# A change to a kernel

A Trainium2 kernel in raw Bass. Each change is traced through the code before it is run; then its result is given, and at the end why.

## The inputs

From the reference program:

~~~python
D_MODEL = 1024
BATCH = 1
SEQ = 256
DEPTH = 2
N_MIXERS = 2
HEAD_DIM = 64
FOX_HEADS = D_MODEL // HEAD_DIM
DIL_HEADS = D_MODEL // HEAD_DIM
DIL_CONFIGS = ((128, 1), (512, 4), (2048, 16))
N_DIL_GROUPS = len(DIL_CONFIGS)
ROPE_THETA = 500000.0
ROPE_DIM = HEAD_DIM // 4
D_FF = 2816
Q_BLOCK = 128
EPS = 1e-6
MACARON_WEIGHT = 0.5
N_SUBLAYERS = 3
N_FOX_LAYERS = (DEPTH + 1) // 2
N_DIL_LAYERS = DEPTH // 2
FOX_IN = 3 * FOX_HEADS * HEAD_DIM + FOX_HEADS
DIL_IN = N_DIL_GROUPS * 3 * DIL_HEADS * HEAD_DIM
D_MIX = D_MODEL
C_CONV = D_MIX // 4
NSA_HEADS = 4
C_NSA = NSA_HEADS * HEAD_DIM
C_SGU = D_MIX // 4
C_POOL = D_MIX // 4
CONV_K = 31
CMP_LEN = 32
CMP_STRIDE = 16
SEL_LEN = 64
SEL_TOPK = 16
WINDOW = 512
SGU_CHUNK = 128
SGU_GROUPS = 4
POOL_WINDOWS = (2, 4, 8, 16)
FFN_DIM = 2816
FFN_CONV_K = 3
ROPE_THETA_2 = 10000.0
RMS_EPS = 1e-6
LN_EPS = 1e-5
NEG_INF = -1e30
FORCE_SCORE = 1e6
N_IN = 2 * C_CONV + C_NSA + 6 * HEAD_DIM + 3 * NSA_HEADS + 2 * C_SGU + C_POOL
def setup_inputs(seed=0):
    out = dict(first_inputs(seed))
    for name, value in second_inputs(seed + 1).items():
        if name != "x":
            out[name + "_2"] = value
    return out
def setup_inputs(seed=0):
    import zlib
    import numpy as np
    out = dict(_drawn_inputs(seed))
    spreads = {}
    factors = {'mod_b': 3.858,
     'norm_g': 5.755,
     'fox_q_g': 8.0,
     'fox_k_g': 8.0,
     'dil_q_g': 8.0,
     'dil_k_g': 8.0,
     'conv_dw_b_2': 90.253,
     'conv_ln_b_2': 200.0,
     'nsa_pe_k_2': 64.0,
     'nsa_pe_v_2': 20.953,
     'sgu_ln_g_2': 24.744,
     'sgu_ln_b_2': 64.0,
     'norm_mix_pre_2': 5.233,
     'norm_mix_post_2': 6.956,
     'norm_ffn_pre_2': 4.793,
     'norm_ffn_post_2': 6.844,
     'conv_ln_g_2': 64.0,
     'nsa_ck_w1_2': 8.0,
     'nsa_ck_w2_2': 8.0,
     'nsa_cv_w1_2': 3.291,
     'sgu_b_2': 8.0,
     'pool_scale_2': 8.0,
     'ffn_conv_b_2': 8.0}
    for name, (base, spread) in spreads.items():
        noise = np.random.default_rng([zlib.crc32(name.encode()), seed]).standard_normal(out[name].shape)
        drawn = base * np.exp(spread * noise) if base else spread * noise
        out[name] = __import__('jax').numpy.asarray(drawn.astype(out[name].dtype))
    for name, factor in factors.items():
        out[name] = (out[name] * factor).astype(out[name].dtype)
    return out
~~~

## The kernel

This version passes the check below. Parts that the changes do not touch are left out, as marked.

~~~python
from contextlib import ExitStack
import numpy as np
import concourse.bass as bass
from concourse import mybir
F32 = mybir.dt.float32
F32R = mybir.dt.float32r
I32 = mybir.dt.int32
ALU = mybir.AluOpType
ACT = mybir.ActivationFunctionType
AX = mybir.AxisListType
P = 128
T = 256
NT = T // P
D = 1024
KC = D // P
# ... lines 16 to 21 left out
STEP = 4096
HALF, QUARTER = STEP // 2, STEP // 4
# ... lines 24 to 29 stand in the diff
MODQ = 18
FIRST = 4
# ... lines 32 to 43 left out
CMP_LEN, CMP_STRIDE = 32, 16
# ... lines 45 to 51 left out
PHASES = [("ffn0", UPQ + DOWNQ), ("fox", 4 * 6), ("fox_out", 8), ("ffn1", UPQ + DOWNQ),
          ("ffn2", UPQ + DOWNQ), ("dil", 4 * 6 * GROUPS), ("dil_out", 8), ("ffn3", UPQ + DOWNQ),
          ("mix0", 16), ("mix0_out", 8), ("ffn4", UPQ + DOWNQ),
          ("mix1", 16), ("mix1_out", 8), ("ffn5", UPQ + DOWNQ)]
BASE, QUARTERS = {}, 0
for _name, _n in PHASES:
    BASE[_name] = QUARTERS
    QUARTERS += _n
HALVES = QUARTERS // 2
NORM_AT = [BASE[n] for n, _ in PHASES if not n.endswith("_out")]
POOL_Q = [BASE[_f] + 4 * _j + 5 for _f in ("ffn4", "ffn5") for _j in range(UPS)]
UP_BANKS = (0, 2)
MIX_BANKS = (0, 2, 4, 0)
DOWN_BANK = 2
MIX_CHUNKS = (6, 7, 4, 5, 2, 3, 0, 1)
# ... lines 67 to 90 left out
KONST, NKONST = {}, 0
# ... lines 92 to 101 left out
class Tick:
# ... lines 103 to 107 left out
    def settle(self, back=0):
        v = self.n - back
        self.eng.wait_ge(self.sem, v if self.it is None else self.it * self.per + v)
# ... lines 111 to 115 left out
def build(nc, a, out):
    ctx = ExitStack()
    with ctx:
# ... lines 119 to 135 left out
        ring_lo = over("ring_lo", slab_at["ring"], [P, SLOTS, HALF], F32R)
        w_hi = over("w_hi", slab_at["w_hi"], [P, SPLITS, QUARTER], F32R)
# ... lines 138 to 165 left out
        warm = sb("warm", [P, 1])
        ps = ctx.enter_context(nc.psum_tensor("ps", [P, 8, 512], F32))
# ... lines 168 to 171 left out
        eps_col, ln_eps_col = [konst[:, KONST[n]:KONST[n] + 1] for n in ("eps", "ln_eps")]
# ... lines 173 to 224 left out
        slot_full = [sem(f"slot_full{i}") for i in range(SLOTS)]
        w_hi_ready, w_lo_ready, w_lo_pool = sem("w_hi_ready"), sem("w_lo_ready"), sem("w_lo_pool")
        part_done = sem("part_done")
        quarter_done = sem("quarter_done")
# ... lines 229 to 233 left out
        col_sum, col_ready = sem("col_sum"), sem("col_ready")
        gate_sum, gate_ready = sem("gate_sum"), sem("gate_ready")
        cact_ready = sem("cact_ready")
        dve_tick, act_tick, pool_tick = sem("dve_tick"), sem("act_tick"), sem("pool_tick")
# ... lines 238 to 256 left out
        mu_sum, cd_ready, csq_ready, var_sum, cn_ready, conv_hi, conv_out = [sem(n) for n in ("mu_sum", "cd_ready", "csq_ready", "var_sum", "cn_ready", "conv_hi", "conv_out")]
# ... lines 258 to 265 left out
        def _(sp):
# ... lines 267 to 277 left out
            with sp.Fori(1, whole) as i:
                for r in range(SLOTS):
                    sp.wait_ge(quarter_done, i * (2 * SLOTS) + 2 * (r - SLOTS + 1))
                    sp.dma_start(ring[:, r, :], a["stream"][i * SLOTS + r, :, :]).then_inc(slot_full[r], 16)
            for h in range(whole * SLOTS, HALVES):
                sp.wait_ge(quarter_done, 2 * (h - SLOTS + 1))
                sp.dma_start(ring[:, h % SLOTS, :], a["stream"][h, :, :]).then_inc(slot_full[h % SLOTS], 16)
# ... lines 285 to 289 left out
        def _(pool):
# ... lines 291 to 297 left out
            def split(f):
                q0 = BASE[f"ffn{f}"] + 5
                def step(j, it):
                    q = q0 + 4 * j
                    pool.wait_ge(w_hi_ready, val(it, q + 1, TURNQ))
                    slot, cs = (q // 2) % SLOTS, slice((q % 2) * QUARTER, (q % 2 + 1) * QUARTER)
                    nc.gpsimd.tensor_tensor(ring_lo[:, slot, cs], ring[:, slot, cs], w_hi[:, q % SPLITS, :], ALU.subtract).then_inc(w_lo_pool, 1)
                for j in range(PEEL):
                    step(j, None)
                with pool.Fori(0, TURNS) as it:
                    for r in range(RING):
                        step(PEEL + r, it)
# ... lines 310 to 321 left out
            def mod_load(q, r):
                pool.dma_start(mring[:, r, :], a["mod"][q, :, r * QUARTER:(r + 1) * QUARTER]).then_inc(mod_in[r], 16)
# ... lines 324 to 358 left out
        def _(pe):
# ... lines 360 to 366 left out
            def quarter(q, it, per, lhs, out_of, first, last, ends=False):
                low_part(q, it, per)
                slot, half, buf = (q // 2) % SLOTS, (q % 2) * QUARTER, q % SPLITS
                order = [(i, tt) for tt in range(NT) for i in range(2)] if ends else [(i, tt) for i in range(2) for tt in range(NT)]
                for n, (i, tt) in enumerate(order):
                    hi = w_hi[:, buf, i * 512:(i + 1) * 512]
                    lo = ring_lo[:, slot, half + i * 512:half + (i + 1) * 512]
                    x_hi, x_lo = lhs(i, tt)
                    dst = out_of(i, tt)
                    nc.tensor.matmul(dst, x_lo, hi, start=first(i), stop=False)
                    nc.tensor.matmul(dst, x_hi, lo, start=False, stop=False)
                    mm = nc.tensor.matmul(dst, x_hi, hi, start=False, stop=last(i))
                    if ends and n in (1, 2):
                        mm.then_inc(part_done, 1)
                mm.then_inc(quarter_done, 1)
            def up(q, bank, it=None, per=0, fresh=None, after=None):
                for r in range(4):
                    if fresh is not None:
# ... lines 385 to 388 left out
                    quarter(q + r, it, per, lhs, lambda i, tt: ps[:, bank + tt, :],
                            lambda i: r == 0 and i == 0, lambda i: r == 3 and i == 1)
                    if after is not None:
                        after(r)
            def up_turned(q, bank, it, per, fresh):
                for r in range(4):
                    if fresh is not None:
                        pe.wait_ge(fresh[0], fresh[1] + r + 1)
                    low_part(q + r, it, per)
                    slot, half, buf = ((q + r) // 2) % SLOTS, ((q + r) % 2) * QUARTER, (q + r) % SPLITS
                    for i in range(2):
                        for b in range(4):
                            o = i * 512 + b * P
                            hi, lo = w_hi[:, buf, o:o + P], ring_lo[:, slot, half + o:half + o + P]
                            x_hi, x_lo = h_hi[:, 2 * r + i, :], h_lo[:, 2 * r + i, :]
                            dst = ps[:, bank + b // 2, (b % 2) * T:(b % 2 + 1) * T]
                            nc.tensor.matmul(dst, hi, x_lo, start=(r == 0 and i == 0 and b % 2 == 0), stop=False)
                            nc.tensor.matmul(dst, hi, x_hi, start=False, stop=False)
                            mm = nc.tensor.matmul(dst, lo, x_hi, start=False, stop=(r == 3 and i == 1 and b % 2 == 1))
                    mm.then_inc(quarter_done, 1)
            def down(q, kk, count, parts, bank):
# ... lines 410 to 433 stand in the diff
                o = kk * T + tt * P
                return hid_hi[:, o:o + P], hid_lo[:, o:o + P]
            def norm(m):
                def turn(c, tt):
                    return nc.tensor.transpose(ps[:, 4 + c // 2, (c % 2) * T + tt * P:(c % 2) * T + (tt + 1) * P],
                                               xn[:, tt, c * P:(c + 1) * P], ident)
                pe.wait_ge(xn_ready, 2 * m + 1)
                if m > 0:
                    pe.wait_ge(x_ready, 2 * m)
                for c in range(KC):
                    turn(c, 0)
                pe.wait_ge(xn_ready, 2 * m + 2)
                for c in range(KC):
                    mm = turn(c, 1)
                    if c % 2 == 1:
                        mm.then_inc(norm_T, 1)
            def mod_cols(layer, subs, bank=0):
# ... lines 451 to 453 left out
                for s in subs:
                    for kind in range(2):
                        for c in range(KC):
# ... lines 457 to 459 left out
                            at = (s * 2 + kind) * KC + c
                            mm = nc.tensor.matmul(ps[:, bank, at:at + 1], accs[:, o:o + P], ones[:, 0:1], start=True, stop=True)
                mm.then_inc(col_sum, 1)
            def gates(layer, s, bank=6):
                pe.wait_ge(mod_used, 4 * (MODQ * layer + 6 * s + 6 - FIRST))
                for half in range(2):
                        g = 6 * layer + 2 * s + half
                        if g >= 2:
                            pe.wait_ge(gate_ready, g - 1)
                        o = (MODQ * layer + 6 * s + 4 + half) % ACCS * 512
                        nc.tensor.matmul(ps[:, bank + half, :], ones, accs[:, o:o + 512], start=True, stop=True).then_inc(gate_sum, 1)
            def ffn(f, conv, m):
                q0 = BASE[f"ffn{f}"]
                v0 = UPS * (f - 4) if conv else UPS * f
                def step(j, it):
                    if v0 + j >= RING or it is not None:
# ... lines 476 to 484 left out
                for kk in range(DOWNQ):
                    if kk % 2 == 0:
# ... lines 487 to 493 stand in the diff
                def turn_qk(z, it):
                    pe.wait_ge(qn_ready, val(it, z + 1, 4))
# ... lines 496 to 512 left out
            def fox():
                def logits():
                    pe.wait_ge(norm_lo, 4 * 2)
                    pe.wait_ge(wf_ready, 1)
                    for k in range(KC):
# ... lines 518 to 520 left out
                        mm = nc.tensor.matmul(out, wf_hi[:, k, :], h_hi[:, k, :], start=False, stop=(k == KC - 1))
# ... lines 522 to 546 left out
                def scores(p, turned):
                    pe.wait_ge(qk_copied, turned)
# ... lines 549 to 671 left out
            def attention_out(name, a_0, k):
# ... lines 673 to 677 left out
                            mm = nc.tensor.transpose(ps[:, b, cc * T + tt * P:cc * T + (tt + 1) * P], xn[:, tt, c * P:(c + 1) * P], ident)
                    mm.then_inc(o_T, 1)
# ... lines 680 to 686 stand in the diff
                q0 = BASE[f"mix{l}"]
                bA, bC, bD = MIX_BANKS[0:3]
                def part(j, r, bank):
# ... lines 690 to 694 left out
                    quarter(q0 + 4 * j + r, None, 0, lhs, lambda i, tt: ps[:, bank + tt, :],
# ... lines 696 to 703 left out
                def turn_qk(group, bank):
                    for n in range(4):
                        b = 4 * group + n
                        for tt in range(NT):
# ... lines 708 to 715 left out
                            mm = nc.tensor.transpose(ps[0:HD, bank + n // 2, o:o + P], src, ident)
                    mm.then_inc(q_T, 1)
                def pooled():
                    pe.wait_ge(mix_in, 48 + 32 * l)
                    for g in range(4):
                        o = KONST2["pool"] + g * (T + P)
                        h0 = (g % 2) * HD
                        dst = ps[h0:h0 + HD, 7, (g // 2) * T:(g // 2) * T + T]
                        nc.tensor.matmul(dst, dv[:, 0, g * HD:(g + 1) * HD], k2[:, o:o + T], start=True, stop=False)
                        mm = nc.tensor.matmul(dst[:, P:T], dv[:, 1, g * HD:(g + 1) * HD], k2[:, o + T:o + T + P], start=False, stop=True)
# ... lines 726 to 803 left out
                def out_chunk(kk):
                    down(BASE[f"mix{l}_out"], kk, KC, lambda k, tt: h_parts(MIX_CHUNKS[k], tt), DOWN_BANK)
# ... lines 806 to 841 left out
                out_chunk(0)
                values(0)
                turn_probs(1)
                out_chunk(1)
# ... lines 846 to 852 left out
                out_chunk(2)
# ... lines 854 to 859 left out
                out_chunk(3)
                turn_heads()
                pe.wait_ge(csq_ready, l + 1)
                for c in range(2):
                    mm = nc.tensor.matmul(ps[:, 6, T:2 * T], mean, csq[:, c, :], start=(c == 0), stop=(c == 1))
# ... lines 865 to 874 stand in the diff
            mod_cols(0, [0])
            ffn(0, False, 0)
            mod_cols(0, [1])
            norm(1)
            fox()
            mod_cols(0, [2], 6)
            norm(2)
            ffn(1, False, 2)
            mod_cols(1, [0])
            norm(3)
            ffn(2, False, 3)
            mod_cols(1, [1, 2])
            norm(4)
            qkv(BASE["dil"], 4, 2, GROUPS, 4)
            attention(GROUPS, HEADS, 4 + 4 * GROUPS, 2 + 2 * GROUPS, dil_bufs)
            attention_out("dil_out", HEADS, 1)
            norm(5)
            ffn(3, False, 5)
            for l in range(LAYERS):
                norm(6 + 2 * l)
                mixer(l)
                norm(7 + 2 * l)
                ffn(4 + l, True, 7 + 2 * l)
        @block.scalar
        def _(act):
            tick = Tick(act, act_tick)
            def split(first, end, it=None, per=0):
                for q in range(first, min(end, QUARTERS)):
                    half = q // 2
                    if q % 2 == 0 or q == first:
                        act.wait_ge(slot_full[half % SLOTS], val(it, 16 * (half // SLOTS + 1), 16 * (per // (2 * SLOTS))))
                    if q >= SPLITS:
                        act.wait_ge(quarter_done, val(it, q - SPLITS + 1, per))
                    nc.scalar.activation(w_hi[:, q % SPLITS, :], ring[:, half % SLOTS, (q % 2) * QUARTER:(q % 2 + 1) * QUARTER],
                                         ACT.Copy).then_inc(w_hi_ready, 1)
            def split_step(q, it=None, per=0):
                split(q + LEAD, q + LEAD + 4, it, per)
            def norm(m):
                nc.scalar.activation(warm[:, :], eps_col, ACT.Sqrt)
                for tt in range(NT):
                    if m > 0 and tt == 1:
                        act.wait_ge(x_half, m)
                        tick.mark(nc.scalar.activation(xn[:, 1, 0:512], x[:, 1, 0:512], ACT.Square, scale=D ** -0.5, accum_out=ms[:, 1:2]))
                        tick.settle()
                        tick.mark(nc.scalar.activation(ms[:, 4:5], ms[:, 1:2], ACT.Identity, bias=eps_col))
                        act.wait_ge(x_ready, 2 * m)
                        tick.mark(nc.scalar.activation(xn[:, 1, 512:D], x[:, 1, 512:D], ACT.Square, scale=D ** -0.5, accum_out=ms[:, 5:6]))
                        tick.settle()
                        nc.scalar.activation(rms[:, 1:2], ms[:, 5:6], ACT.Sqrt, bias=ms[:, 4:5]).then_inc(ms_ready, 1)
                        continue
                    if m > 0:
                        act.wait_ge(x_ready, 2 * (m - 1) + tt + 1)
                    tick.mark(nc.scalar.activation(xn[:, tt, :], x[:, tt, :], ACT.Square, scale=D ** -0.5, accum_out=ms[:, tt:tt + 1]))
# ... lines 928 to 933 stand in the diff
                    act.wait_ge(norm_T, 4 * m + b + 1)
                    for c in (2 * b, 2 * b + 1):
# ... lines 936 to 943 left out
                    if m > 0 and b == 1:
                        split(NORM_AT[m] + LEAD - 1, NORM_AT[m] + LEAD)
            def down_split(f):
                q0 = BASE[f"ffn{f}"] + UPQ
                turned = q0 + DOWNQ // 2 - 1 + SPLITS
                split(q0 + LEAD, turned)
                keep_hi(f, UPS - 1, None)
                if f == 2:
                    split(turned, turned + 6)
                    act.wait_ge(ang_ready, 1)
# ... lines 954 to 960 stand in the diff
                nc.scalar.activation(hid_hi[:, bass.ds(o, 512)], wb[:, half:half + 512], ACT.Copy).then_inc(hid_hi_ready, 1)
            def ffn(f):
                q0 = BASE[f"ffn{f}"]
                def step(j, it):
                    u, b = UPS * f + j, UP_BANKS[j % 2]
                    split_step(q0 + 4 * j, it, TURNQ)
                    act.wait_ge(quarter_done, val(it, q0 + 4 * j + 4, TURNQ))
# ... lines 968 to 977 left out
            def ffn_conv(f):
                q0, v0 = BASE[f"ffn{f}"], UPS * (f - 4)
# ... lines 980 to 989 left out
                split(q0 + LEAD, q0 + 4)
                for j in range(PEEL + RING):
                    step(j, None)
                with act.Fori(1, TURNS) as it:
# ... lines 994 to 1000 stand in the diff
                        return c if it is None else it * per + c
                    def copy_qk(z, j):
                        act.wait_ge(qk_T, at(z + 1, 4))
                        buf = bufs["qT"] if j < 2 else bufs["kT"]
                        o = at((j % 2) * 1024, PAIRS * T)
                        nc.scalar.activation(buf[:, bass.ds(o, 1024)], psf[:, 6 * 512:8 * 512], ACT.Copy).then_inc(qk_copied, 1)
                    for j in range(6):
                        split_step(q0 + 4 * j, it, 24)
                        act.wait_ge(quarter_done, at(q0 + 4 * j + 4, 24))
                        b = UP_BANKS[j % 2]
                        if j < 4:
# ... lines 1012 to 1014 left out
                            nc.scalar.activation(rs16[:, :], ss16[:, :], ACT.Sqrt, bias=eps_col).then_inc(rs_ready, 1)
# ... lines 1016 to 1024 left out
            def fox():
                def squares(z):
                    b = UP_BANKS[FOX_STEPS.index(("qk", z)) % 2]
                    act.wait_ge(quarter_done, BASE["fox"] + FOX_END["qk", z] + 1)
# ... lines 1029 to 1032 left out
                def roots(z):
                    act.wait_ge(ss_ready, z + 1)
                    nc.scalar.activation(rs16[:, :], ss16[:, :], ACT.Sqrt, bias=eps_col).then_inc(rs_ready, 1)
                def keep_v(i):
                    b = UP_BANKS[FOX_STEPS.index(("v", i)) % 2]
                    act.wait_ge(quarter_done, BASE["fox"] + FOX_END["v", i] + 1)
# ... lines 1039 to 1058 left out
                def keep_out(i, c0, c1, bank):
                    act.wait_ge(o_T, i + 1)
                    nc.scalar.activation(h_hi[:, c0:c1, :].rearrange("p c t -> p (c t)"), ps[:, bank, 0:(c1 - c0) * T], ACT.Copy).then_inc(oT_hi, 1)
                for n in range(33):
                    w = n - 1
                    if n < 31:
                        split(BASE["fox"] + n + LEAD, BASE["fox"] + n + LEAD + 1)
# ... lines 1066 to 1085 left out
            def attention(G, a_0, bufs):
# ... lines 1087 to 1090 left out
                for h in range(HEADS + 1):
                    if h < HEADS:
# ... lines 1093 to 1095 left out
                        for i, (lo, hi) in enumerate(((0, S1), (S1, SW))):
                            ins = nc.scalar.activation(prob[h % 2][:, lo:hi], s[:, lo:hi], ACT.Exp, scale=-1.0,
# ... lines 1098 to 1103 left out
                        nc.scalar.activation(probT[(h - 1) % 2][:, 512:1024], psf[:, 2048:2560], ACT.Copy).then_inc(pT_act, 1)
            def attention_out(k, name):
# ... lines 1106 to 1112 stand in the diff
                segs = [(0, T), (T, 2 * T), (NS1, NS1 + P), (NS1 + P, NS1 + 2 * P),
                        (NS1 + 2 * P, NS1 + 2 * P + NCMP), (NS1 + 2 * P + NCMP, NS1 + NS0)]
                def exps(h):
# ... lines 1116 to 1119 left out
                    for k, (lo, hi) in enumerate(segs):
                        ins = nc.scalar.activation(nsaP[h % 2][:, lo:hi], nsaS[h % 2][:, lo:hi], ACT.Exp, scale=-1.0,
                                                   bias=nmax[:, h % 2, k:k + 1], accum_out=lsum[:, h % 4, k:k + 1])
                    ins.then_inc(nexp_ready, 1)
                def weighed(h):
# ... lines 1125 to 1127 left out
                    for k, (lo, hi) in enumerate(segs):
                        pr = nsaP[h % 2][:, lo:hi]
# ... lines 1130 to 1132 left out
                act.wait_ge(quarter_done, q0 + 4)
# ... lines 1134 to 1138 left out
                act.wait_ge(quarter_done, q0 + 8)
# ... lines 1140 to 1148 left out
                act.wait_ge(quarter_done, q0 + 12)
# ... lines 1150 to 1163 left out
                act.wait_ge(quarter_done, q0 + 16)
# ... lines 1165 to 1172 left out
                nc.scalar.activation(lnv[:, 4:6], lnv[:, 0:4].rearrange("p (t w) -> p t w", t=NT)[:, :, 1], ACT.Sqrt, bias=ln_eps_col).then_inc(zstd_ready, 1)
# ... lines 1174 to 1187 left out
                nc.scalar.activation(wb[:, 0:T], ps[:, 6, T:2 * T], ACT.Sqrt, bias=ln_eps_col).then_inc(cstd_ready, 1)
                split(q0 + 22, q0 + 23)
                act.wait_ge(cn_ready, l + 1)
                for c in range(2):
                    g, b = COLS["conv_g"] + 2 * l + c, COLS["conv_lb"] + 2 * l + c
# ... lines 1193 to 1201 stand in the diff
                nc.scalar.activation(rms[:, 2:3], ms[:, 2:3], ACT.Sqrt, bias=eps_col).then_inc(yms_ready, 1)
                o += D
                act.wait_ge(part_done, 2 * (6 + k) + 2)
                tick.mark(nc.scalar.activation(xn[:, 1, 0:512], psf[:, o:o + 512], ACT.Square, scale=D ** -0.5, accum_out=ms[:, 3:4]))
                tick.settle()
                tick.mark(nc.scalar.activation(ms[:, 6:7], ms[:, 3:4], ACT.Identity, bias=eps_col))
                act.wait_ge(quarter_done, end)
                tick.mark(nc.scalar.activation(xn[:, 1, 512:D], psf[:, o + 512:o + D], ACT.Square, scale=D ** -0.5, accum_out=ms[:, 7:8]))
                tick.settle()
                nc.scalar.activation(rms[:, 3:4], ms[:, 7:8], ACT.Sqrt, bias=ms[:, 6:7]).then_inc(yms_ready, 1)
# ... lines 1212 to 1215 left out
            nc.scalar.activation(cact[:, :], cols[:, COLS["c"]:COLS["c"] + KC], ACT.Silu).then_inc(cact_ready, 1)
            act.wait_ge(x_in, 16 * 2)
            act.wait_ge(konst_in, 16 * 3)
            norm(0)
# ... lines 1220 to 1222 left out
            split(2, LEAD)
            ffn(0)
            norm(1)
            norm_parts(1)
            fox()
            norm(2)
            norm_parts(2)
            ffn(1)
            norm(3)
            norm_parts(3)
            ffn(2)
            norm(4)
            norm_parts(4)
            qkv(BASE["dil"], 4, 2, dil_bufs, GROUPS)
            split(BASE["dil_out"] + LEAD, BASE["dil_out"] + 4)
            attention(GROUPS, HEADS, dil_bufs)
            attention_out(1, "dil_out")
            norm(5)
            norm_parts(5)
            ffn(3)
            for l in range(LAYERS):
                norm(6 + 2 * l)
                norm_parts(6 + 2 * l)
                mixer(l)
                post_norm(BASE[f"mix{l}_out"] + 8, 2 * l, DOWN_BANK)
                norm(7 + 2 * l)
                norm_parts(7 + 2 * l)
                ffn_conv(4 + l)
                post_norm(BASE[f"ffn{4 + l}"] + UPQ + DOWNQ, 2 * l + 1, DOWN_BANK)
        @block.vector
        def _(dve):
# ... lines 1254 to 1257 left out
            def split(first, end, it=None, per=0):
                for q in range(first, min(end, QUARTERS)):
                    if q in POOL_Q:
                        continue
                    dve.wait_ge(w_hi_ready, val(it, q + 1, per))
                    slot, cs = (q // 2) % SLOTS, slice((q % 2) * QUARTER, (q % 2 + 1) * QUARTER)
                    v.tensor_tensor(ring_lo[:, slot, cs], ring[:, slot, cs], w_hi[:, q % SPLITS, :], ALU.subtract).then_inc(w_lo_ready, 1)
            def split_step(q, it=None, per=0):
                split(q + LEAD, q + LEAD + 4, it, per)
            def norm(m):
                for tt in range(NT):
                    dve.wait_ge(ms_ready, 2 * m + tt + 1)
                    tick.mark(v.reciprocal(rstd[:, tt:tt + 1], rms[:, tt:tt + 1]))
# ... lines 1271 to 1276 stand in the diff
                        src = ps[:, 4 + b, (c % 2) * T:(c % 2 + 1) * T]
                        if m < 6:
# ... lines 1279 to 1287 left out
                    if m > 0 and b == 1:
                        split(NORM_AT[m] + LEAD - 1, NORM_AT[m] + LEAD)
            def mod_begin(first, end):
                for q in range(first, end):
                    dve.wait_ge(first_in[q], 16 * len(mod_first[q]))
                    dst = accs[:, q * 512:(q + 1) * 512]
                    for k in range(KC):
# ... lines 1295 to 1298 left out
                        if k == 0:
                            tick.mark(v.tensor_scalar(dst, src, c, None, ALU.mult))
                            continue
                        tick.settle()
                        ins = v.scalar_tensor_tensor(out=dst, in0=src, scalar=c, in1=dst, op0=ALU.mult, op1=ALU.add)
                        if k < KC - 1:
                            tick.mark(ins)
                    ins.then_inc(first_done, 1)
            def mod_quarter(q, big, r):
                tmp = wc[:, 0:512]
                dve.wait_ge(mod_in[r], big * 16 + 16)
                for i in range(2):
# ... lines 1311 to 1318 left out
                    dst = accs[:, bass.ds(q * 512, 512)] if r == 3 and i == 1 else tmp
                    ins = v.scalar_tensor_tensor(out=dst, in0=src, scalar=c, in1=tmp, op0=ALU.mult, op1=ALU.add)
# ... lines 1321 to 1340 left out
            def gates(layer, s, bank=6):
                for half in range(2):
                        dve.wait_ge(gate_sum, 6 * layer + 2 * s + half + 1)
                        g = gate[:, s, half * 512:(half + 1) * 512]
                        v.tensor_tensor(g, ps[:, bank + half, :], g, ALU.add).then_inc(gate_ready, 1)
            def update(u, end, s, weight, bank):
                w = (wa, wb)
                for tt, lo, hi in ((0, 0, D), (1, 0, 512), (1, 512, D)):
                    if hi == 512:
                        dve.wait_ge(part_done, 2 * u + 2)
                    elif tt == 0:
                        dve.wait_ge(part_done, 2 * u + 1)
                    else:
                        dve.wait_ge(quarter_done, end)
# ... lines 1355 to 1358 left out
                    v.tensor_tensor(x[:, tt, lo:hi], x[:, tt, lo:hi], w[tt][:, lo:hi], ALU.add).then_inc(x_half if hi == 512 else x_ready, 1)
            def update_normed(k, s, bank):
                w = (wa, wb)
                for tt in range(NT):
                    dve.wait_ge(yms_ready, 2 * k + tt + 1)
                    tick.mark(v.reciprocal(rstd[:, 2 + tt:3 + tt], rms[:, 2 + tt:3 + tt]))
                    o = (bank + 2 * tt) * 512
                    for lo, hi in ((0, D),) if tt == 0 else ((0, 512), (512, D)):
                        tick.settle()
                        tick.mark(v.scalar_tensor_tensor(out=w[tt][:, lo:hi], in0=psf[:, o + lo:o + hi], scalar=rstd[:, 2 + tt:3 + tt],
                                                         in1=gate[:, s, lo:hi], op0=ALU.mult, op1=ALU.mult))
                        tick.settle()
                        v.tensor_tensor(x[:, tt, lo:hi], x[:, tt, lo:hi], w[tt][:, lo:hi], ALU.add).then_inc(x_half if hi == 512 else x_ready, 1)
            def ffn(f):
                q0 = BASE[f"ffn{f}"]
# ... lines 1374 to 1376 left out
                def keep(j, it):
                    dve.wait_ge(hid_hi_ready, val(it, UPS * f + j + 1, turn))
                    o, half = val(it, j * 512, turn * 512), (j % 2) * 512
                    v.tensor_tensor(hid_lo[:, bass.ds(o, 512)], wb[:, half:half + 512], hid_hi[:, bass.ds(o, 512)], ALU.subtract).then_inc(hid_ready_all, 1)
                def step(j, it):
                    u, b = UPS * f + j, UP_BANKS[j % 2]
                    for r in range(4):
                        split(q0 + 4 * j + LEAD + r, q0 + 4 * j + LEAD + r + 1, it, 4 * turn)
# ... lines 1385 to 1389 left out
                    half = (j % 2) * 512
                    v.tensor_tensor(wb[:, half:half + 512], ps[:, b + 1, :], wa[:, 0:512], ALU.mult).then_inc(h_ready, 1)
# ... lines 1392 to 1398 left out
                        step(peel + r, it)
                tick.leave(UPS // turn)
# ... lines 1401 to 1407 stand in the diff
                            angles(0)
                    if f == 2 and q == turned + 3:
                        angles(1)
                    if f < 3 and q - d0 - 4 in GATES[f]:
                        dve.wait_ge(gate_in, 16 if f < 2 else 32)
                        gates(*GATES[f][q - d0 - 4])
                    split(q, q + 1)
                    if rest and (q - d0 - LEAD) % 3 != 2:
# ... lines 1416 to 1419 left out
                update((0, 2, 3, 5)[f], d0 + DOWNQ, 0 if f in (0, 2) else 2, 0.5, DOWN_BANK)
            def ffn_conv(f):
                q0, v0, l = BASE[f"ffn{f}"], UPS * (f - 4), f - 4
                acc = wb[:, :].rearrange("p (c t) -> p c t", c=4)
                def conv(j, it, pair):
                    b = UP_BANKS[j % 2]
                    dve.wait_ge(quarter_done, val(it, q0 + 4 * j + 4, TURNQ))
# ... lines 1427 to 1446 left out
                def val2(it, c):
                    return c if it is None else it * (2 * RING) + c
# ... lines 1449 to 1469 left out
                split(q0 + LEAD, q0 + 4)
# ... lines 1471 to 1477 left out
                d0 = q0 + UPQ
                conv(UPS - 1, None, (0, 1))
# ... lines 1480 to 1486 stand in the diff
                    posf = rtmp[:, 3, 0:NT]
                    freq = rows[:, ROWS["inv_freq"]:ROWS["inv_freq"] + ROPE_HALF]
# ... lines 1489 to 1642 left out
            def attention(G, a_0, bufs, masks):
# ... lines 1644 to 1653 left out
                for h in range(HEADS + 2):
                    if h < HEADS:
# ... lines 1656 to 1658 left out
                        for i, (lo, hi, tile, keys) in enumerate(((0, S1, 1, T), (S1, SW, 0, P))):
                            at = DIL_AT[tile]
                            raw = psf[:, at:at + G * T].rearrange("p (g n) -> p g n", g=G)[:, :, 0:keys]
                            neg = s[:, lo:hi].rearrange("p (g n) -> p g n", g=G)
# ... lines 1663 to 1674 left out
            def attention_out(k, name):
                for b in range(4):
                    dve.wait_ge(oT_hi, OT_FOX + b + 1)
# ... lines 1678 to 1684 stand in the diff
                dve.wait_ge(mix_in, 48 + 32 * l)
                tick.mark(v.memset(cv[:, :, 0:TAPS - 1], 0.0))
# ... lines 1687 to 1692 left out
                def maxes(h):
# ... lines 1694 to 1697 left out
                    for k, (lo, hi, b, o) in enumerate(segs):
                        m = KONST2["nsa1"] + lo if lo < NS1 else KONST2["nsa0"] + lo - NS1
                        ins = v.tensor_tensor_reduce(out=nsaS[h % 2][:, lo:hi], in0=ps[:, (bC, bD)[h % 2] + b, o:o + hi - lo], in1=k2[:, m:m + hi - lo], scale=-1.0,
# ... lines 1701 to 1725 left out
                for dst, xx, cs in ((t[0], x1, c), (t[1], x2, s), (t[2], x2, c), (t[3], x1, s)):
                    tick.mark(v.tensor_tensor(dst, xx, cs, ALU.mult))
# ... lines 1728 to 1742 left out
                for k, (tt, b) in enumerate(branch):
                    src = gt[:, tt, :].rearrange("p (h b) -> p h b", b=3)[:, :, b]
                    late = k2[:, KONST2["late"]:KONST2["late"] + 1] if k == 4 else 1.0
# ... lines 1746 to 1810 left out
                dve.wait_ge(cd_ready, l + 1)
                v.tensor_tensor(cd, cd, wb[:, 0:T].unsqueeze(1).broadcast_to([P, 2, T]), ALU.mult).then_inc(cn_ready, 1)
# ... lines 1813 to 1819 stand in the diff
            dve.wait_ge(konst_in, 16 * 3)
            norm(0)
# ... lines 1822 to 1824 left out
            norm_parts(0)
            split(2, LEAD)
# ... lines 1827 to 1848 stand in the diff
            dve.wait_ge(late_in, 32)
            attention(GROUPS, HEADS, dil_bufs, [gate[:, 0, 0:GROUPS * T], konst[:, far:far + GROUPS * P]])
            attention_out(1, "dil_out")
            update(4, BASE["dil_out"] + 8, 1, 1.0, 4)
            norm(5)
            norm_parts(5)
            ffn(3)
            for l in range(LAYERS):
                norm(6 + 2 * l)
# ... lines 1858 to 1860 left out
                update_normed(2 * l, 2 * l, DOWN_BANK)
                norm(7 + 2 * l)
                norm_parts(7 + 2 * l)
                ffn_conv(4 + l)
                update_normed(2 * l + 1, (2 * l + 1) % 3, DOWN_BANK)
def _steps(w):
    n = w.shape[1] // 512
    return w.reshape(KC, P, n, 512).transpose(2, 1, 0, 3).reshape(n, P, STEP)
# ... lines 1869 to 1875 left out
def _fox_columns(w):
    at = {"q": 0, "k": HEADS * HD, "v": 2 * HEADS * HD}
    parts = []
    for what, i in FOX_STEPS:
        if what == "qk":
            parts += [w[:, at[c] + i * 256:at[c] + (i + 1) * 256] for c in "qk"]
        else:
            parts.append(w[:, at["v"] + i * 512:at["v"] + (i + 1) * 512])
    return np.concatenate(parts, axis=1)
# ... lines 1885 to 1890 left out
def _constants():
# ... lines 1892 to 1914 left out
    late = (np.arange(P) >= CMP_LEN - 1).astype(np.float32)[:, None]
# ... lines 1916 to 1920 left out
def kernel(x, c, positions, mod_w, mod_b, norm_g, ffn_w_gate, ffn_w_up, ffn_w_down, fox_w_in, fox_b_f,
# ... lines 1922 to 1929 left out
    parts = []
# ... lines 1931 to 1982 left out
~~~

## The check

Each version is built for the chip and then run in the instruction-level simulator with its race detector on. The run must end, and the outputs must be finite and agree with the reference within bounds. A version can fail by a data race, a semaphore race, a deadlock, NaN or inf, wrong values, a read of memory that it has not written, or a refusal by the build. The simulator fills memory that was never written with NaN and refuses most reads of bytes that still belong to an earlier tile. The race detector takes semaphore waits and drains, with what follows from them, as order. Queue order serves between TensorE's matmuls and transposes, except in the row-tile case below; on another engine it does not order a compute instruction's write after an earlier compute instruction's read, whatever the distance. It also counts as data races, when nothing orders them, two engines on one PSUM bank and 32-partition quadrant, reads included; two matmuls from different row tiles of one tiling mode into one bank and quadrant; and two Pool instructions in which different Q7 cores both read or both write the same 16 partitions, the cores being counted from each operand's start partition. A wait on an engine's compute instruction covers its earlier compute instructions. Most reads of SBUF or PSUM bytes last written under another tensor's name are refused, padding included.

## Change 1, to the kernel above

~~~diff
--- before.py
+++ after.py
@@ -24,6 +24,7 @@
 SLOTS = 4
 SPLITS = 4
 LEAD = 3
+TAIL = 3
 RING = 2
 UPQ, DOWNQ = 4 * UPS, FC
 GROUPS = 3
@@ -410,24 +411,29 @@
                 def lhs(i, tt):
                     return parts(kk, tt)
                 quarter(q + kk, None, 0, lhs, lambda i, tt: ps[:, bank + 2 * tt + i, :], lambda i: kk == 0, lambda i: kk == count - 1, kk == count - 1)
-            def down_last(q, count, parts, bank):
-                for kk in (count - 2, count - 1):
+            def down_last(q, count, parts, bank, late=None):
+                tail = range(count - TAIL, count)
+                def three(kk, tt, i):
+                    slot, half, buf = ((q + kk) // 2) % SLOTS, ((q + kk) % 2) * QUARTER, (q + kk) % SPLITS
+                    x_hi, x_lo = parts(kk, tt)
+                    hi = w_hi[:, buf, i * 512:(i + 1) * 512]
+                    lo = ring_lo[:, slot, half + i * 512:half + (i + 1) * 512]
+                    dst = ps[:, bank + 2 * tt + i, :]
+                    nc.tensor.matmul(dst, x_lo, hi, start=False, stop=False)
+                    nc.tensor.matmul(dst, x_hi, lo, start=False, stop=False)
+                    return nc.tensor.matmul(dst, x_hi, hi, start=False, stop=(kk == count - 1))
+                for kk in tail:
+                    if late is not None and kk == late[0]:
+                        pe.wait_ge(late[1], late[2])
                     low_part(q + kk, None, 0)
-                for tt in range(NT):
-                    for kk in (count - 2, count - 1):
-                        slot, half, buf = ((q + kk) // 2) % SLOTS, ((q + kk) % 2) * QUARTER, (q + kk) % SPLITS
-                        x_hi, x_lo = parts(kk, tt)
-                        for i in range(2):
-                            hi = w_hi[:, buf, i * 512:(i + 1) * 512]
-                            lo = ring_lo[:, slot, half + i * 512:half + (i + 1) * 512]
-                            dst = ps[:, bank + 2 * tt + i, :]
-                            nc.tensor.matmul(dst, x_lo, hi, start=False, stop=False)
-                            nc.tensor.matmul(dst, x_hi, lo, start=False, stop=False)
-                            mm = nc.tensor.matmul(dst, x_hi, hi, start=False, stop=(kk == count - 1))
-                            if kk == count - 1 and tt + i == 1:
-                                mm.then_inc(part_done, 1)
-                        if tt == 1:
-                            mm.then_inc(quarter_done, 1)
+                    for i in range(2):
+                        mm = three(kk, 0, i)
+                mm.then_inc(part_done, 1)
+                for kk in tail:
+                    mm = three(kk, 1, 0)
+                mm.then_inc(part_done, 1)
+                for kk in tail:
+                    three(kk, 1, 1).then_inc(quarter_done, 1)
             def h_parts(kk, tt):
                 return h_hi[:, kk, tt * P:(tt + 1) * P], h_lo[:, kk, tt * P:(tt + 1) * P]
             def hid_parts(kk, tt):
@@ -487,7 +493,7 @@
                         pe.wait_ge(hid_ready_all, UPS * f + kk // 2 + 1)
                     if f < 3 and kk in GATES[f]:
                         gates(*GATES[f][kk])
-                    if kk < DOWNQ - 2:
+                    if kk < DOWNQ - TAIL:
                         down(q0 + UPQ, kk, DOWNQ, hid_parts, DOWN_BANK)
                 down_last(q0 + UPQ, DOWNQ, hid_parts, DOWN_BANK)
             def qkv(q0, z0, w0, groups, m):
@@ -680,7 +686,7 @@
                 for kk in range(KC):
                     if kk % 2 == 0:
                         pe.wait_ge(oT_lo, OT_FOX + kk // 2 + 1)
-                    if kk < KC - 2:
+                    if kk < KC - TAIL:
                         down(BASE[name], kk, KC, h_parts, 4)
                 down_last(BASE[name], KC, h_parts, 4)
             def mixer(l):
@@ -865,10 +871,7 @@
                 mm.then_inc(var_sum, 1)
                 pe.wait_ge(no_out, l + 1)
                 out_chunk(4)
-                out_chunk(5)
-                pe.wait_ge(conv_out, l + 1)
-                out_chunk(6)
-                out_chunk(7)
+                down_last(BASE[f"mix{l}_out"], KC, lambda k, tt: h_parts(MIX_CHUNKS[k], tt), DOWN_BANK, (6, conv_out, l + 1))
             pe.wait_ge(x_in, 16 * 2)
             pe.wait_ge(konst_in, 16 * 3)
             norm(0)
@@ -928,6 +931,8 @@
                     tick.settle()
                     nc.scalar.activation(rms[:, tt:tt + 1], ms[:, tt:tt + 1], ACT.Sqrt, bias=eps_col).then_inc(ms_ready, 1)
             def norm_parts(m):
+                if m > 0 and m != 2:
+                    split(NORM_AT[m] + LEAD - 2, NORM_AT[m] + LEAD - 1)
                 if m < 6:
                     act.wait_ge(col_ready, min(m + 1, 5))
                 for b in range(4):
@@ -954,7 +959,7 @@
                     nc.scalar.activation(rope[:, :, :, :].rearrange("p w t n -> p (w t n)"),
                                          rtmp[:, 0:2, :].rearrange("p w n -> p (w n)"), ACT.Sin).then_inc(rope_ready, 1)
                     turned += 6
-                split(turned, q0 + DOWNQ + LEAD - 1)
+                split(turned, q0 + DOWNQ + LEAD - 2)
             def keep_hi(f, j, it):
                 act.wait_ge(h_ready, val(it, UPS * f + j + 1))
                 o, half = val(it, j * 512, RING * 512), (j % 2) * 512
@@ -994,7 +999,7 @@
                     for r in range(RING):
                         step(PEEL + r, it)
                 gelu(UPS - 1, None)
-                split(q0 + UPQ + 4, q0 + UPQ + DOWNQ + LEAD - 1)
+                split(q0 + UPQ + 4, q0 + UPQ + DOWNQ + LEAD - 2)
             def qkv(q0, z0, w0, bufs, groups):
                 def group(it):
                     def at(c, per):
@@ -1106,7 +1111,7 @@
                 for b in range(4):
                     act.wait_ge(o_T, OT_FOX + b + 1)
                     nc.scalar.activation(h_hi[:, 2 * b:2 * b + 2, :].rearrange("p c t -> p (c t)"), ps[:, b, :], ACT.Copy).then_inc(oT_hi, 1)
-                split(BASE[name] + 4, BASE[name] + 8 + LEAD - 1)
+                split(BASE[name] + 4, BASE[name] + 8 + LEAD - 2)
             def mixer(l):
                 q0 = BASE[f"mix{l}"]
                 bA, bC, bD = MIX_BANKS[0:3]
@@ -1193,9 +1198,10 @@
                     tick.mark(nc.scalar.activation(hT[:, c, :], cd[:, c, :], ACT.Silu, scale=cols[:, g:g + 1], bias=cols[:, b:b + 1]))
                 tick.settle()
                 nc.scalar.activation(h_hi[:, 0:2, :], hT[:, 0:2, :], ACT.Copy).then_inc(conv_hi, 1)
-                split(q0 + 23, q0 + 24 + LEAD - 1)
+                split(q0 + 23, q0 + 24 + LEAD - 2)
             def post_norm(end, k, bank):
                 o = bank * 512
+                nc.scalar.activation(warm[:, :], eps_col, ACT.Sqrt)
                 act.wait_ge(part_done, 2 * (6 + k) + 1)
                 tick.mark(nc.scalar.activation(xn[:, 0, :], psf[:, o:o + D], ACT.Square, scale=D ** -0.5, accum_out=ms[:, 2:3]))
                 tick.settle()
@@ -1271,6 +1277,8 @@
                     tick.settle()
                     v.tensor_scalar(xn[:, tt, :], x[:, tt, :], rstd[:, tt:tt + 1], None, ALU.mult).then_inc(xn_ready, 1)
             def norm_parts(m):
+                if m > 0 and m != 2:
+                    split(NORM_AT[m] + LEAD - 2, NORM_AT[m] + LEAD - 1)
                 for b in range(4):
                     dve.wait_ge(norm_hi, 4 * m + b + 1)
                     for c in (2 * b, 2 * b + 1):
@@ -1401,7 +1409,7 @@
                 d0 = q0 + UPQ
                 turned = d0 + DOWNQ // 2 - 1 + SPLITS
                 rest = list(range(t0 + MOD_UP * UPS, t1)) if mod else []
-                for q in range(d0 + LEAD, d0 + DOWNQ + LEAD - 1):
+                for q in range(d0 + LEAD, d0 + DOWNQ + LEAD - 2):
                     if q == turned:
                         keep(UPS - 1, None)
                         if f == 2:
@@ -1480,7 +1488,7 @@
                 conv(UPS - 1, None, (2, 3))
                 split(d0 + 4, d0 + 5)
                 join(UPS - 1, None)
-                split(d0 + 5, d0 + DOWNQ + LEAD - 1)
+                split(d0 + 5, d0 + DOWNQ + LEAD - 2)
             def angles(w):
                 ang = rtmp[:, 2, :]
                 if w == 0:
@@ -1678,7 +1686,7 @@
                     two = slice(2 * b, 2 * b + 2)
                     v.tensor_tensor(h_lo[:, two, :].rearrange("p c t -> p (c t)"), ps[:, b, :],
                                     h_hi[:, two, :].rearrange("p c t -> p (c t)"), ALU.subtract).then_inc(oT_lo, 1)
-                split(BASE[name] + 4, BASE[name] + 8 + LEAD - 1)
+                split(BASE[name] + 4, BASE[name] + 8 + LEAD - 2)
             def mixer(l):
                 q0 = BASE[f"mix{l}"]
                 bA, bC, bD = MIX_BANKS[0:3]
@@ -1813,7 +1821,7 @@
                 split(q0 + 22, q0 + 23)
                 dve.wait_ge(conv_hi, l + 1)
                 v.tensor_tensor(flat(h_lo, 0), flat(hT, 0), flat(h_hi, 0), ALU.subtract).then_inc(conv_out, 1)
-                split(q0 + 23, q0 + 24 + LEAD - 1)
+                split(q0 + 23, q0 + 24 + LEAD - 2)
             dve.wait_ge(cact_ready, 1)
             mod_begin(0, 3)
             dve.wait_ge(x_in, 16 * 2)
@@ -1827,22 +1835,22 @@
             dve.wait_ge(wf_hi_ready, 1)
             v.tensor_tensor(wf_lo[:, :, :], wf[:, :, :], wf_hi[:, :, :], ALU.subtract).then_inc(wf_ready, 1)
             ffn(0)
+            norm(1)
             mod_cols(0, [1], 2)
-            norm(1)
             norm_parts(1)
             fox()
             far = KONST["dil"]
             update(1, BASE["fox_out"] + 8, 1, 1.0, 0)
+            norm(2)
             mod_cols(0, [2], 3, 6)
-            norm(2)
             norm_parts(2)
             ffn(1)
+            norm(3)
             mod_cols(1, [0], 4)
-            norm(3)
             norm_parts(3)
             ffn(2)
+            norm(4)
             mod_cols(1, [1, 2], 5)
-            norm(4)
             norm_parts(4)
             qk(BASE["dil"], 4, GROUPS)
             split(BASE["dil_out"] + LEAD, BASE["dil_out"] + 4)
~~~

### Trace

1. Diff, in order.
- `TAIL = 3` is added beside `SPLITS = 4`, `LEAD = 3`.
- `down_last`: tail of three quarters, `late` argument, order (tt 0), (tt 1, i 0), (tt 1, i 1); touches `w_hi`, `ring_lo`, banks `bank..bank+3`, `part_done`, `quarter_done`.
- PE ffn and `attention_out`: `down` runs up to `count - TAIL`.
- PE mixer: chunks 5 to 7 go to `down_last`, with `conv_out` as the late wait.
- Scalar and vector `norm_parts`: a split of quarter `NORM_AT[m] + 1`, except for m = 0 and 2.
- Scalar and vector closing splits in ffn, ffn_conv, attention_out and mixer: end at `LEAD - 2`, one quarter fewer.
- Scalar `post_norm`: a warm `Sqrt` into `warm`.
- Vector main sequence: `norm(m)` moves ahead of `mod_cols` for m = 1 to 4; touches PSUM banks 0 and 6, `xn_ready`, `col_ready`.

2. Does the three-quarter tail starve the four `w_hi` buffers? With E the first quarter of the next phase, the tail is E-3, E-2, E-1. The split of q waits `quarter_done` for `q - SPLITS + 1`. For E-1 that means quarter E-5 done, for E quarter E-4. Both are issued through `down` before the tail. The split of E+1 needs E-3, the first increment of the final loop. The closing splits now stop after E, and no tail quarter sits behind a split of E+1. On the stream side, the half holding E needs quarters E-8 and E-7 done. No cycle.

3. Do the counts of `down_last` hold? `part_done` rises after the last tt 0 product (i = 1, kk = count-1) and after the last tt 1, i 0 product: two per phase, as `if ends and n in (1, 2)` gave before in the mixer. `quarter_done` rises three times, in order kk = count-3, count-2, count-1, each on that quarter's last matmul. Readers: `update` reads the first two banks after `2 * u + 1`, bank+2 after `2 * u + 2`, bank+3 after `end`; the remaining matmuls write only later banks. Closed by the order of the three loops.

4. Are the split sequences contiguous? ffn0: scalar ends with `split(turned, q0 + DOWNQ + LEAD - 2)`, last quarter E; `norm_parts(1)` then splits E+1, and at b = 1 E+2. The vector loop ends at d0+DOWNQ, also E. For m = 2, fox has its own loop `n < 31`, whose last split is `BASE["fox"] + 30 + LEAD` = fox+33. As fox and fox_out hold 24 + 8 quarters, that is E+1, which explains `m != 2`. The mixer ends with q0+24 = E. dil_out ends at BASE+8 = E. Each number is split once. The fox_out matmul lines are left out.

5. Does the shorter vector loop in `ffn` drop work? The offset removed is q-d0 = 23 (DOWNQ = 2816/128 = 22). There `(q - d0 - LEAD) % 3` is 20 % 3 = 2, so no `rest` step ran there. A gate with kk = 19 would be lost; the contents of `GATES` are left out, so that point stays undecided.

6. Mixer tail: can `conv_out` deadlock? PE waits for it before `low_part(q + 6)`, after `low_part(q + 5)`. The vector engine issues `conv_out` after `split(q0 + 22, q0 + 23)` and `conv_hi`. Scalar's split of q0+22 needs q0+18 done, which is kk = 2; `conv_hi` follows with no printed wait on kk = 5. Quarters q0+23 and q0+24 are split after `conv_out` and need kk = 3 and kk = 4. Chunks 0 and 1 of `h_hi`, `h_lo` are `MIX_CHUNKS[6]`, `[7]`, first read after the wait. No cycle.

7. `post_norm`'s warm `Sqrt` reads `eps_col` and writes `warm`. Neighbouring writes of `warm` in `norm` are separated by `tick.settle()` calls, whose waits cover earlier scalar instructions. Closed.

8. The vector reorder for m = 1, 3, 4. PE `mod_cols` uses its default `bank=0` there. PE `norm` transposes into `ps[:, 4 + c // 2, ...]`, banks 4 to 7. So a vector read of bank 0 after vector `norm` meets no transpose. Later up-phase writes of bank 0 need the `norm_parts` outputs, which follow `mod_cols` on the vector queue. Scalar's wait on `col_ready` in `norm_parts` comes after its part in `norm`, so the vector engine reaches `mod_cols`. No cycle.

9. The same reorder for m = 2: is bank 6 safe? PE issues `mod_cols(0, [2], 6)` and then `norm(2)`. The sums go to `ps[:, 6, at:at + 1]` with at = (2*2 + kind)*8 + c, columns 32 to 47. PE then increments `col_sum`. The vector call `mod_cols(0, [2], 3, 6)` names the same bank; its body is left out, but it is the counterpart of `col_sum` and must take the sums out of PSUM.

PE `norm(2)` waits `xn_ready` ≥ 5 and `x_ready` ≥ 4, then issues `turn(c, 0)`. For c = 4 the destination is bank 4 + 2 = 6, columns 0 to 127: the very columns of the sums. For c = 5 it is bank 6, columns 256 to 383.

10. What orders the vector read before that transpose? Before the change the vector queue ran `mod_cols` and then `norm(2)`, so the increment of `xn_ready` to 5 came after the read, and PE's wait covered it. After the change `norm(2)` increments `xn_ready` to 5 and 6 first, and the read of bank 6 follows. PE needs nothing later: `norm` on PE is printed whole, and holds only the `xn_ready` and `x_ready` waits. `x_ready` = 4 comes from `update(1, ...)`, also ahead of the read. `col_ready` is awaited by scalar in `norm_parts`, which gates the reading of `norm_T`, not the transposes. PE `mod_cols` ends with `mm.then_inc(col_sum, 1)` and has no wait behind it.

So the PE writes of bank 6 and the vector read of bank 6 have no order. Both touch all four quadrants. The Trainium skill's page on PSUM states that a TensorE write and a VectorE read of one bank and quadrant at once raise `PSUM_COLLISION`. The same bytes are also overwritten, so stale or replaced sums could follow.

11. Weighing. The missing order on bank 6 at m = 2 holds on every schedule, since no wait joins the two accesses, and the race detector goes by order, not by timing. Wrong modulation columns would be a later consequence. The open point on `GATES` ranks below. The tail of three, the splits and the mixer wait hold. The forecast is a data race between PE `norm(2)` and vector `mod_cols(0, [2], 3, 6)`.

Verdict before the run: it fails with a data race (chance of passing: 5 in 100).

### Result

The version failed with a data race.

~~~text
PsumBankConflict: PSUM bank conflict (core 0): DVE READ(ps) and the earlier PE WRITE(ps) both use PSUM bank 6, partitions 0-31, and nothing orders them: the earlier instruction is PE instruction #2062 and engine DVE is only synchronized with PE instructions through #2056.
Prior Instruction I-2240 :  PE Matmult out=[dt.float32@ps_set+3328:[[4096, 128], [1, 128]]] in=[dt.float32@konst_set:[[1282, 128], [1, 128]], dt.float32@xn_set+640:[[2048, 128], [1, 128]]] start_tensor_calc=True stop_tensor_calc=True is_transpose=True tile_size=(128, 128) tile_position=(0, 0) 
Current Instruction I-11062 : DVE TensorTensor wait:S[col_sum]>=3 out=[dt.float32@modcol_set+32:[[48, 128], [1, 16]]] in=[dt.float32@ps_set+3104:[[4096, 128], [1, 16]], dt.float32@cols_set+48:[[732, 128], [1, 16]]] op=AluOpType.add  update:S[dve_tick]++1
~~~

## Trying a fix

Steps 9 and 10 found this. The DVE read at `ps_set+3104`, columns 32 to 47 of bank 6, is vector `mod_cols(0, [2], 3, 6)`. PE's write at 3328 is `turn(5, 0)`, #2062, beyond the covered #2056. The vector call must precede `norm(2)`; modes 1, 3, 4 use bank 0.

~~~diff
--- before.py
+++ after.py
@@ -1842,6 +1842,6 @@
             far = KONST["dil"]
             update(1, BASE["fox_out"] + 8, 1, 1.0, 0)
+            mod_cols(0, [2], 3, 6)
             norm(2)
-            mod_cols(0, [2], 3, 6)
             norm_parts(2)
             ffn(1)
~~~

The read of bank 6 again precedes both `xn_ready` increments of `norm(2)`, and a wait on them covers earlier vector instructions, so every transpose follows it. No count or allocation changes. The other three moved calls read bank 0, outside the transposes' banks 4 to 7, and precede their `norm_parts`. A second fault could remain in the left-out contents of `GATES` or in fox_out's left-out matmul lines; the printed split and tail counts hold. Chance of passing: 84 in 100.

The patched version passed the check.

The run confirms that restoring the vector order for m = 2 cures the fault; it was not run on a chip. It gives up one of the four reorders, in which `norm(2)` went ahead of the sums. The other three stay. That they read bank 0 on the vector engine was inferred from a left-out default, and the pass shows no conflict there. `GATES` and the fox_out lines stay unread, though the check passes with them.

## Why change 1 failed

The deciding rule is in the check, and the Trainium skill's page on PSUM gives the hardware side: two engines on one bank and quadrant need an order. In the original kernel the vector read stood ahead of `norm(2)`, so PE's wait on `xn_ready` covered it.

A chip would likely give wrong results too (not run). `turn(4, 0)` writes columns 0 to 127 of bank 6, over the unread sums, and the vector engine still has the second half of `norm(2)` to do before reading them.

The trace in hindsight. The forecast was right, by the right cause. Step 9 placed sums and transposes in bank 6, and step 10 decided it by finding no PE wait after the vector read. Both hold.

Step 9 inferred the vector read from a left-out body; the message confirms it with `wait:S[col_sum]>=3`. Step 8 likewise assumed that vector `mod_cols` reads bank 0 by default, and step 5 left `GATES` open. The patched version keeps the shortened loop, the tail, the splits and the other three reorders, so its pass settles those doubts for the simulator only.

To carry over. When a PSUM access is moved after its engine's increment, find which other engine waits on that increment, whether its later accesses, reads included, fall in the same bank and quadrant, and whether anything else orders them. Here the wait on `xn_ready` also protected bank 6 through vector program order, but only for the one call whose bank `norm` reuses.
